# A change to a kernel

A Trainium2 kernel in raw Bass. Each change is traced through the code before it is run; then its result is given, and at the end why.

## The inputs

From the reference program:

~~~python
D_MODEL = 1024
BATCH = 1
SEQ = 256
DEPTH = 1
N_MIXERS = 2
N_ATTN_LAYERS = (DEPTH + N_MIXERS - 1) // N_MIXERS
N_FOURIER_LAYERS = DEPTH // N_MIXERS
N_DIFF_HEADS = 8
DIFF_HEAD_DIM = D_MODEL // N_DIFF_HEADS // 2
DIFF_V_DIM = 2 * DIFF_HEAD_DIM
Q_BLOCK = 128
N_FOURIER_GROUPS = 4
FOURIER_GROUP_DIM = D_MODEL // N_FOURIER_GROUPS
N_EXPERT_GROUPS = 4
EXPERTS_PER_GROUP = 4
N_EXPERTS = N_EXPERT_GROUPS * EXPERTS_PER_GROUP
EXPERT_TOP_K = 2
D_EXPERT = D_MODEL // 2
N_ADA = 6
ADA_INIT_SCALE = 0.5
EPS = 1e-6
N_ATTN_HEADS = 8
ATTN_HEAD_DIM = 64
KV_LATENT = 256
N_IDX_HEADS = 8
IDX_HEAD_DIM = 32
TOPK_MAX = 256
N_RWKV_HEADS = 8
RWKV_HEAD_DIM = 64
DECAY_LORA = 64
AAA_LORA = 64
GATE_LORA = 160
N_GROUPS = 4
EXPERTS_PER_GROUP_2 = 8
N_EXPERTS_2 = N_GROUPS * EXPERTS_PER_GROUP_2
D_EXPERT_2 = 512
TOP_K_EXPERTS = 2
NORM_EPS = 1e-6
GN_EPS = 64e-5
ATTN_W = N_ATTN_HEADS * ATTN_HEAD_DIM
RWKV_W = N_RWKV_HEADS * RWKV_HEAD_DIM
IDX_Q_W = N_IDX_HEADS * IDX_HEAD_DIM
def setup_inputs(seed=0):
    out = dict(first_inputs(seed))
    for name, value in second_inputs(seed + 1).items():
        if name != "x":
            out[name + "_2"] = value
    return out
def setup_inputs(seed=0):
    import zlib
    import numpy as np
    out = dict(_drawn_inputs(seed))
    spreads = {}
    factors = {'norm_mix': 6.666,
     'norm_ffn': 4.158,
     'attn_lam_q1': 3.155,
     'attn_lam_k1': 102.712,
     'attn_lam_q2': 6.639,
     'attn_lam_k2': 8.0,
     'attn_subln': 4.716,
     'router_group_b': 8.0,
     'router_expert_b': 7.964,
     'mix_norm_g_2': 4.313,
     'kv_norm_g_2': 28.621,
     'q_norm_g_2': 30.375,
     'k_norm_g_2': 32.938,
     'rwkv_w2_2': 5.41,
     'rwkv_a0_2': 7.459,
     'rwkv_k_k_2': 200.0,
     'rwkv_k_a_2': 8.0,
     'rwkv_ln_w_2': 200.0,
     'rwkv_ln_b_2': 197.439,
     'moe_norm_g_2': 14.388,
     'router_expert_bias_2': 32.474,
     'rwkv_w0_2': 2.686}
    for name, (base, spread) in spreads.items():
        noise = np.random.default_rng([zlib.crc32(name.encode()), seed]).standard_normal(out[name].shape)
        drawn = base * np.exp(spread * noise) if base else spread * noise
        out[name] = __import__('jax').numpy.asarray(drawn.astype(out[name].dtype))
    for name, factor in factors.items():
        out[name] = (out[name] * factor).astype(out[name].dtype)
    return out
~~~

## The kernel

This version passes the check below. Parts that the changes do not touch are left out, as marked.

~~~python
import math
from contextlib import ExitStack
import numpy as np
import concourse.bass as bass
from concourse import mybir
F32 = mybir.dt.float32
I32 = mybir.dt.int32
ALU = mybir.AluOpType
ACT = mybir.ActivationFunctionType
X = mybir.AxisListType.X
P = 128
S = 256
# ... lines 13 to 32 left out
def build(nc, inp, out, debug=None, until=99):
    ctx = ExitStack()
    with ctx:
# ... lines 36 to 38 left out
        def sem(name):
            if name not in sems:
                sems[name] = nc.alloc_semaphore(name)
            return sems[name]
# ... lines 43 to 71 left out
        before = sb("before", P)
# ... lines 73 to 94 left out
        def cell(i, kc=8, w=512):
            return ring[:, i * CELL:i * CELL + kc * w].rearrange("p (c n) -> p c n", c=kc)
        def w_cols(ap, a, b):
            return ap[:, a:b].rearrange("(c p) n -> p c n", p=P)
# ... lines 99 to 112 left out
        def load_perm(sp):
            vectors = (inp["norm_ffn"][0], inp["ada_b"][0, 3 * D:4 * D], inp["ada_b"][0, 4 * D:5 * D],
                       inp["moe_norm_g_2"][0], inp["ada_b_2"][0, 3 * D:4 * D], inp["ada_b_2"][0, 4 * D:5 * D])
# ... lines 116 to 136 left out
        def load_ada(sp, pieces_):
            for i in pieces_:
                if ada_earlier(i):
                    sp.wait_ge(sem(f"ada_used{ada_turn(i)}"), ada_earlier(i))
                if i < FIRST_ADA:
                    sp.dma_start(first_slot(i), inp["ada_w"][0][i * P:(i + 1) * P, 0:2 * D]).then_inc(sem(f"ada_loaded{i}"), 16)
                else:
                    sp.dma_start(side_slot(i), ada_source(inp["ada_w"][0], i // 4, i % 4)).then_inc(
# ... lines 145 to 166 left out
        def load_ada2(sp, k):
# ... lines 168 to 170 left out
            sp.dma_start(ada2_at(k), inp["ada_w_2"][0][k * P:(k + 1) * P, 2 * D:6 * D]).then_inc(sem(f"ada2_loaded{k % 2}"), 16)
# ... lines 172 to 191 left out
        def load_gate_bias(sp, dst):
            for i, m in enumerate((2, 5)):
                sp.dma_start(dst[:, i * D:(i + 1) * D], inp["ada_b_2"][0:1, m * D:(m + 1) * D]).then_inc(sem("g2_bias"), 16)
# ... lines 195 to 247 left out
            if apart:
                root(0)
                square(1)
            else:
                square(1)
                root(0)
            root(1)
        def rms_vector(v, n, t, out3, weight=None, name="xn_ready", perm=False):
            v.wait_ge(sem("ssq"), NT * n + t + 1)
            v.tensor_scalar(small[:, 10 + t:11 + t], small[:, 8 + t:9 + t], 1.0 / D, EPS, ALU.mult, ALU.add).then_inc(
                sem("ms_done"), 1)
            v.wait_ge(sem("root"), NT * n + t + 1)
            v_step(v.reciprocal(small[:, 14 + t:15 + t], small[:, 12 + t:13 + t]))
            if perm:
                ins = v.tensor_scalar(out3[:, t, :].rearrange("p (c q) -> p c q", c=KC),
                                      x3[:, t, :].rearrange("p (q c) -> p c q", c=KC),
                                      small[:, 14 + t:15 + t], None, ALU.mult)
            elif weight is None:
                ins = v.tensor_scalar(out3[:, t, :], x3[:, t, :], small[:, 14 + t:15 + t], None, ALU.mult)
            else:
                ins = v.scalar_tensor_tensor(out3[:, t, :], x3[:, t, :], small[:, 14 + t:15 + t], weight,
                                             ALU.mult, ALU.mult)
            ins.then_inc(sem(name), 1)
        def hT_tensor(pe, n, t):
            pe.wait_ge(sem("xn_ready"), NT * n + t + 1)
            for c in range(KC):
                o = (c % 2) * S + t * P
                last = pe.transpose(ps[4 + c // 2][:, o:o + P], xn3[:, t, c * P:(c + 1) * P], ident[:, :])
                if c % 2 and t == NT - 1:
                    last.then_inc(sem("hT_psum"), 1)
        def hT_args(n, c):
            m = 2 * (n % 2) * KC
            o = (c % 2) * S
            return hT[:, c, :], ps[4 + c // 2][:, o:o + S], modc[:, m + c:m + c + 1], modc[:, m + KC + c:m + KC + c + 1]
        HT_VECTOR, HT_SCALAR = (0, 1, 4, 5), (2, 3, 6, 7)
        def hT_vector(v, n):
            v.wait_ge(sem("modc_ready"), n + 1)
            for c in HT_VECTOR:
                v.wait_ge(sem("hT_psum"), 4 * n + c // 2 + 1)
                dst, src, scale, shift = hT_args(n, c)
                v.tensor_scalar(dst, src, scale, shift, ALU.mult, ALU.add).then_inc(sem("hT_done_v"), 1)
        def hT_scalar(act, n):
            act.wait_ge(sem("modc_ready"), (1, 2, 3, 4)[n])
            for c in HT_SCALAR:
                act.wait_ge(sem("hT_psum"), 4 * n + c // 2 + 1)
                dst, src, scale, shift = hT_args(n, c)
                act.activation(dst, src, ACT.Identity, scale=scale, bias=shift).then_inc(sem("hT_done_a"), 1)
        def hT_wait(eng, n, c=KC - 1):
            eng.wait_ge(sem("hT_done_v"), 4 * n + len([x for x in HT_VECTOR if x <= c]))
            a = len([x for x in HT_SCALAR if x <= c])
            if 4 * n + a:
                eng.wait_ge(sem("hT_done_a"), 4 * n + a)
        def router_width(ne):
            return 32 if 4 + ne <= 32 else 64
        def router_w(ne):
            w = router_width(ne)
            return tmp[:, 2048:2048 + KC * w].rearrange("p (c n) -> p c n", c=KC)
        part_logits = tmp[:, 3072:3072 + S]
        def router_pick(pool, ne):
            w = router_width(ne)
            p_step(pool.tensor_copy(unused[:, 0:4 + ne], ident[:, 0:4 + ne]))
            for j in range(1, P // w):
                ins = pool.tensor_tensor(unused[:, 0:4 + ne], unused[:, 0:4 + ne], ident[:, j * w:j * w + 4 + ne], ALU.add)
                if j < P // w - 1:
                    p_step(ins)
            ins.then_inc(sem("router_pick"), 1)
        def router_tensor(pe, k, ne):
            w, rw = router_width(ne), router_w(ne)
            tiles = P // w
            pe.wait_ge(sem(f"router{k}"), 64 if k == 0 else 48)
            for c in range(KC):
                hT_wait(pe, 2 * k + 1, c)
                j = c % tiles
                last = pe.matmul(ps[0][j * w:(j + 1) * w, 0:S], rw[:, c, :], hT[:, c, :], start=(c < tiles), stop=(c >= KC - tiles))
            last.then_inc(sem("part_psum"), 1)
            pe.wait_ge(sem("router_pick"), k + 1)
            pe.wait_ge(sem("part_out"), k + 1)
            for t in range(NT):
                last = pe.matmul(ps[t][:, 0:4 + ne], part_logits[:, t * P:(t + 1) * P], unused[:, 0:4 + ne], start=True, stop=True)
            last.then_inc(sem("logits"), 1)
# ... lines 328 to 333 stand in the diff
                    sem(f"m1_loaded{i}"), 16)
        MOE = [[inp["expert_w_gate"][0], inp["expert_w_up"][0], inp["expert_w_down"][0]],
               [inp["expert_w_gate_2"][0], inp["expert_w_up_2"][0], inp["expert_w_down_2"][0]]]
        def expert_cell(i):
            return cell(i) if i % 3 < 2 else cell(i, 4, 1024)
        def load_expert(sp, k, cells):
            for i in cells:
                sp.dma_start(ring[:, i * CELL:(i + 1) * CELL], MOE[k][i % 3][i // 3:i // 3 + 1, :, :].rearrange(
                    "o (p c) n -> p (o c n)", p=P)).then_inc(
                    sem(f"moe{k}_loaded{i}"), 16)
        rows_0 = acc[:, 0:512]
        N_ROWS_B = len(ROWS_B) + 6
        def start_sync(sp):
            for i, name in enumerate(("c", "c_2")):
                sp.dma_start(rowsC[8 * i:8 * i + 8, :], inp[name].rearrange("a (r n) -> (a r) n", n=P)).then_inc(
                    sem("c_loaded"), 16)
            load_ada(sp, range(1))
            sp.dma_start(x3, inp["x"][0].rearrange("(t p) d -> p t d", p=P)).then_inc(sem("x_loaded"), 16)
            load_ada(sp, range(1, 4))
            sp.wait_ge(sem("rows_zero"), 1)
            for name, n in ROWS_A:
# ... lines 355 to 361 stand in the diff
                sp.dma_start(rowsB[stB[name]:stB[name] + n, :], src.rearrange("(r n) -> r n", n=P)).then_inc(
                    sem("rowsB_loaded"), 16)
            for i, name in enumerate(("q_norm_g_2", "k_norm_g_2")):
                for h in range(2):
                    sp.dma_start(rowsB[nB + i:nB + i + 1, h * 64:(h + 1) * 64], inp[name]).then_inc(
                        sem("rowsB_loaded"), 16)
            mu = inp["rwkv_mu_2"].rearrange("a n -> (a n)")
            sp.dma_start(rowsB[MU0:MU0 + 14, :], mu[0:14 * P].rearrange("(r n) -> r n", n=P)).then_inc(
# ... lines 370 to 376 stand in the diff
            load_perm(sp)
        def start_pool(pool):
            p_step(pool.memset(ident[:, :], 0.0))
            pool.affine_select(out=ident[:, :], in_=ident[:, :], compare_op=ALU.not_equal, fill=1.0, base=0,
                               pattern=[[-1, P]], channel_multiplier=1).then_inc(sem("ident"), 1)
            pool.memset(rowsB, 0.0)
            pool.memset(rowsA, 0.0).then_inc(sem("rows_zero"), 1)
            pool.wait_ge(sem("rows_zero"), 1)
            p_step(pool.memset(ones[:, :], 1.0))
            p_step(pool.memset(headones[:, :], 1.0))
            p_step(pool.affine_select(out=before[:, :], in_=ones[:, :], compare_op=ALU.is_gt, fill=0.0, base=0,
                                      pattern=[[1, P]], channel_multiplier=-1))
            p_step(pool.memset(headones[0:64, 64:128], 0.0))
            p_step(pool.memset(headones[64:128, 0:64], 0.0))
            pool.iota(slot_ids[:, :], pattern=[[1, SLOTS]], base=0, channel_multiplier=0,
                      allow_small_or_imprecise_dtypes=True).then_inc(sem("const"), 1)
        def start_tensor(pe):
            pe.wait_ge(sem("ident"), 1)
            pe.wait_ge(sem("c_loaded"), 32)
            pe.transpose(ps[2][:, 0:16], rowsC, ident[0:16, 0:16]).then_inc(sem("c_psum"), 1)
            pe.wait_ge(sem("cond"), 1)
            for k in range(2):
                sum_first(pe, k)
            hT_tensor(pe, 0, 0)
            hT_tensor(pe, 0, 1)
            for k in range(2, 6):
                sum_first(pe, k)
            pe.wait_ge(sem("rowsA_loaded"), 16 * len(ROWS_A))
            pe.transpose(ps[0][:, 0:P], rowsA, ident[:, :]).then_inc(sem("colsA_psum"), 1)
            for k in range(6, 8):
                sum_first(pe, k)
            pe.wait_ge(sem("rows_0"), 1)
            for c in range(4):
                last = pe.transpose(ps[3][:, c * P:(c + 1) * P], rows_0[:, c * P:(c + 1) * P], ident[:, :])
            last.then_inc(sem("modc_psum"), 1)
        def start_scalar(act):
            act.wait_ge(sem("c_psum"), 1)
            act.activation(cond[:, :], ps[2][:, 0:16], ACT.Sigmoid).then_inc(sem("sig_c"), 1)
            rms_scalar(act, 0, xn_sb, ("x_loaded", 16, 16))
            act.wait_ge(sem("ada_used7"), 1)
            act.activation(rows_0, ps[1][:, :], ACT.Copy).then_inc(sem("rows_0"), 1)
        def start_vector(v):
            v.wait_ge(sem("sig_c"), 1)
            v.tensor_tensor(cond[:, :], cond[:, :], ps[2][:, 0:16], ALU.mult).then_inc(sem("cond"), 1)
            rms_vector(v, 0, 0, xn3)
            rms_vector(v, 0, 1, xn3)
            v.wait_ge(sem("colsA_psum"), 1)
            v_step(v.tensor_copy(colsA[:, 0:nA], ps[0][:, 0:nA]))
        H = 8
        U = H * NT
        qkT = tmp[:, :].rearrange("p (w h s) -> p w h s", w=2, h=H)
        v3 = xn3
        sub08 = qk_cols[:, 0:1]
        LAM_INIT = 0.8 - 0.6 * math.exp(0.0)
        sS = acc[:, 0:1536].rearrange("p (b n) -> p b n", b=3)
        aT = acc[:, 1536:2048].rearrange("p (b n) -> p b n", b=2)
        o_heads = side[:, 6144:8192]
        o3 = o_heads.rearrange("p (t d) -> p t d", t=NT)
        dist = (pos_t[:, 0:S], mask_t[:, 0:S])
        st_a = gate_t[:, 0:256]
        ADA_STEPS = (0, 2, 2, 0, 3, 3, 3, 2, 1)
        ada_at = [8 + sum(ADA_STEPS[:h]) for h in range(H + 2)]
        def fill_modc(v, count, vec_scale, vec_shift, ps_shift, ps_scale, norm_col, ada_shift, ada_scale):
            def shaped(a):
                return a.rearrange("p (j c) -> p j c", j=2) if len(ps_shift.shape) == 3 else a
            shift, scale = modc[:, vec_shift:vec_shift + KC], modc[:, vec_scale:vec_scale + KC]
            v_step(v.tensor_tensor(shaped(shift), ps_shift, shaped(ada_shift), ALU.add))
            v_step(v.tensor_tensor(shaped(scale), ps_scale, shaped(ada_scale), ALU.add))
            v.scalar_tensor_tensor(scale, scale, 1.0, norm_col, ALU.add, ALU.mult).then_inc(sem("modc_ready"), 1)
            v.wait_ge(sem("modc_ready"), count)
        def per_head(at, hs):
            return st_a[:, at:at + U].rearrange("p (t h) -> p t h", t=NT)[:, :, hs]
        def head_root(act, n, hs):
            act.wait_ge(sem("o_ms"), n + 1)
            act.activation(per_head(208, hs), per_head(224, hs), ACT.Sqrt).then_inc(sem("o_root"), 1)
        def norm_heads(v, n, hs):
            v.wait_ge(sem("o_sq"), U if n else U - 2)
            v.tensor_scalar(per_head(224, hs), per_head(128, hs), 1.0 / P, EPS, ALU.mult, ALU.add).then_inc(sem("o_ms"), 1)
            v.wait_ge(sem("o_root"), n + 1)
            v_step(v.reciprocal(per_head(240, hs), per_head(208, hs)))
            og = o_heads.rearrange("p (t h d) -> p t h d", t=NT, d=P)
            for t in range(NT):
                o_, r_ = og[:, t, hs, :], per_head(240, hs)[:, t, :]
                ins = v.tensor_tensor(o_, o_, r_.unsqueeze(2).broadcast_to((P, o_.shape[1], P)), ALU.mult)
            ins.then_inc(sem("o_normed"), 1)
        def gate_add(v, i, bank0):
            v.wait_ge(sem("gb_loaded"), 32)
            v.wait_ge(sem("g_psum"), i + 1)
            for n in range(2):
                a = g_b[:, i, n * 512:(n + 1) * 512]
                ins = v.tensor_tensor(a, ps[bank0 + n][:, :], a, ALU.add)
            ins.then_inc(sem("g_out"), 1)
        if True:
            def attention_sync(sp):
                load_ada(sp, range(8, 12))
                for i in (4, 5):
                    sp.wait_ge(sem(f"ada_used{i}"), 1)
                load_attn(sp, (1,))
                for i in (6, 7):
                    sp.wait_ge(sem(f"ada_used{i}"), 1)
                load_attn(sp, (3, 5))
                for i, m in enumerate((2, 5)):
                    sp.dma_start(g_b[:, i, :], inp["ada_b"][0:1, m * D:(m + 1) * D].broadcast_to((P, D))).then_inc(
                        sem("gb_loaded"), 16)
                load_ada(sp, range(12, 24))
                sp.wait_ge(sem("v_psum"), H // 2)
                sp.dma_start(cell(4), w_cols(inp["attn_w_out"][0], 0, 512)).then_inc(sem("wo1_loaded0"), 16)
                load_expert(sp, 0, (0, 2))
                sp.wait_ge(sem("v_psum"), H)
                sp.dma_start(cell(5), w_cols(inp["attn_w_out"][0], 512, 1024)).then_inc(sem("wo1_loaded1"), 16)
                load_expert(sp, 0, (1, 3))
            def attention_pool(pool):
                for t in range(NT):
                    last = pool.iota(dist[t], pattern=[[-1, S]], base=t * P, channel_multiplier=1,
                                     allow_small_or_imprecise_dtypes=True)
                    last.then_inc(sem("dist"), 1)
# ... lines 493 to 500 stand in the diff
                        last = pe.matmul(ps[6][:, w * S:(w + 1) * S], cell(2 * w + h // 4)[:, c, (h % 4) * P:(h % 4 + 1) * P],
                                         hT[:, c, :], start=(c == 0), stop=(c == KC - 1))
                    if half and w:
# ... lines 504 to 511 stand in the diff
                        last = pe.matmul(ps[7][:, t * P:(t + 1) * P], hT[:, c, t * P:(t + 1) * P],
                                         cell(4 + h // 4)[:, c, (h % 4) * P:(h % 4 + 1) * P],
                                         start=(c == 0), stop=(c == KC - 1))
                    if t:
                        last.then_inc(sem("v_psum"), 1)
                def scores(u):
                    h, t = u // NT, u % NT
                    if t == 0:
                        pe.wait_ge(sem("qk_out"), h + 1)
                    if u >= 2:
                        pe.wait_ge(sem("att_biased"), u - 1)
                    for w in range(2):
                        last = pe.matmul(ps[2 * (u % 2) + w][:, 0:S], qkT[w * 64:(w + 1) * 64, 0, h, t * P:(t + 1) * P],
                                         qkT[w * 64:(w + 1) * 64, 1, h, :], start=True, stop=True)
                    last.then_inc(sem("att_scores"), 1)
                def turn(u):
                    pe.wait_ge(sem("att_a"), u + 1)
                    if u:
                        pe.wait_ge(sem("att_aT"), u)
                    for k in range(2):
                        last = pe.transpose(ps[4][:, k * P:(k + 1) * P], sS[:, u % 3, k * P:(k + 1) * P], ident[:, :])
                    last.then_inc(sem("att_aT_psum"), 1)
                def av(u):
                    h = u // NT
                    pe.wait_ge(sem("att_aT"), u + 1)
                    pe.wait_ge(sem("v_out"), h + 1)
                    if u:
                        pe.wait_ge(sem("att_o"), u)
                    for k in range(2):
                        last = pe.matmul(ps[5][:, 0:P], aT[:, u % 2, k * P:(k + 1) * P],
                                         v3[:, k, h * P:(h + 1) * P], start=(k == 0), stop=(k == 1))
                    last.then_inc(sem("att_av"), 1)
                hT_wait(pe, 0)
                def rows_b():
                    pe.wait_ge(sem("rowsB_loaded"), 16 * N_ROWS_B)
                    pe.transpose(ps[5][:, 0:P], rowsB, ident[:, :]).then_inc(sem("colsB_psum"), 1)
                for h in range(H):
                    a, b = 2 * h - 2, 2 * h - 1
                    if h < H:
                        project_qk(h, 0, 0)
                    if h:
                        scores(a)
                    if h < H:
                        project_qk(h, 0, 1)
                    if h:
                        scores(b)
                    project_qk(h, 1, 0)
                    project_qk(h, 1, 1)
                    if h:
                        turn(a)
                    project_v(h, 0)
                    if h:
                        turn(b)
                        if h == 1:
                            pe.wait_ge(sem("colsB_done"), 1)
                        av(a)
                    project_v(h, 1)
                    if h:
                        av(b)
                    else:
                        rows_b()
                scores(U - 2)
                scores(U - 1)
                vec_ready(pe, 2)
                pe.wait_ge(sem("qk_out"), H)
                pe.wait_ge(sem("v_out"), H)
                ada_rows(pe, 2, 6, "g_psum")
                vec_ready(pe, 4)
                pe.wait_ge(sem("att_biased"), U - 1)
                ada_columns(pe, (3,), ps[1][:, 0:KC], "modc_psum", perm=True)
                turn(U - 2)
                ada_columns(pe, (4,), ps[1][:, KC:2 * KC], "modc_psum", perm=True)
                turn(U - 1)
                av(U - 2)
                av(U - 1)
            def attention_scalar(act):
                hT_scalar(act, 0)
                def exponentials(u):
                    act.wait_ge(sem("att_max"), u + 1)
                    for w in range(2):
# ... lines 592 to 732 left out
        def output_sync(sp):
            load_router(sp, 0, inp["router_group_w"][0], inp["router_expert_w"][0].rearrange("d g e -> d (g e)"),
                        inp["router_group_b"], inp["router_expert_b"].rearrange("a g e -> a (g e)"))
# ... lines 736 to 742 left out
        def output_tensor(pe):
# ... lines 744 to 758 left out
            for g in range(4):
# ... lines 760 to 764 left out
                for i, c in enumerate(OT_ORDER):
# ... lines 766 to 768 left out
                    last = pe.matmul(ps[g][:, :], oT[:, c, t * P:(t + 1) * P], cell(4 + n)[:, c, :],
# ... lines 770 to 813 left out
        def load_group(sp, quad, g, experts=(0, 4)):
            j, half = g % 6 // 2, g % 2
# ... lines 816 to 818 left out
            o = half * 2048
# ... lines 820 to 958 left out
        def experts_quads(afterwards):
# ... lines 960 to 994 left out
            def quads_tensor(pe):
                def gather(half):
                    for c in range(4 * half, 4 * half + 4):
                        for t in range(NT):
                            last = pe.matmul((gate_ps, up_ps)[half][:, (c % 4) * P:(c % 4 + 1) * P],
# ... lines 1000 to 1004 left out
                def project(i, g0, bank, gathered=None):
                    for half in range(2):
                        if gathered is not None:
                            pe.wait_ge(sem("q_gat_done"), gathered + half + 1)
                        group_ready(i, g0 + half)
                        w = group(g0 + half).rearrange("p (e c n) -> p e c n", e=4, c=4)
                        for c in range(4 * half, 4 * half + 4):
# ... lines 1012 to 1089 left out
            def quads_scalar(act):
                def take(half, count):
                    act.wait_ge(sem("q_gat_psum"), count)
                    for c in range(4 * half, 4 * half + 4):
                        last = act.activation(xg[:, c, :], (gate_ps, up_ps)[half][:, (c % 4) * P:(c % 4 + 1) * P],
# ... lines 1095 to 1241 left out
        def experts(k, ne, sides, afterwards):
# ... lines 1243 to 1310 left out
            def pairs_tensor(pe):
                def gather(half):
                    for c in range(4 * half, 4 * half + 4):
                        for t in range(NT):
                            last = pe.matmul((gate_ps, up_ps)[half][:, (c % 4) * P:(c % 4 + 1) * P],
# ... lines 1316 to 1392 left out
            def pairs_scalar(act):
                def take(half, count):
                    act.wait_ge(sem("gat_psum" + n), count)
                    for c in range(4 * half, 4 * half + 4):
                        last = act.activation(xg[:, c, :], (gate_ps, up_ps)[half][:, (c % 4) * P:(c % 4 + 1) * P],
# ... lines 1398 to 1454 left out
        def ada2_side(eng, it):
            ws, a = acc[:, 2 * D:4 * D], acc[:, 0:2 * D]
            if eng is nc.sync:
                if not isinstance(it, int) or it:
                    eng.wait_ge(sem("ada2_row_used"), it)
                eng.dma_start(ws, inp["ada_w_2"][0][bass.ds(it * P, P), 0:2 * D]).then_inc(sem("ada2_row_loaded"), 16)
# ... lines 1461 to 1464 left out
        def after_first(sp, last_pair):
            sp.dma_start(g_b[:, 0, :], inp["norm_final"].rearrange("(a n) -> a n", a=1).broadcast_to((P, D))).then_inc(
# ... lines 1467 to 1526 left out
        w_in = inp["w_in_2"][0]
# ... lines 1528 to 1595 left out
        def p2(i, kc=8, w=512):
            return cell(i % MIX_CELLS, kc, w)
# ... lines 1598 to 1615 left out
        kv_up = cell(5)[:, 0:4, :].rearrange("p (c m) n -> p c (m n)", c=2)
# ... lines 1617 to 1620 left out
        if True:
            def project_sync(sp):
                for i in range(2):
                    p2_load(sp, i, p2(i), w_cols(w_in, *pieces[i]))
                for r in range(4):
                    sp.dma_start(krep[:, :, r * 32:(r + 1) * 32], w_cols(w_in, 1024, 1056)).then_inc(sem("ki_loaded"), 16)
                sp.dma_start(wi_w, w_cols(w_in, 1056, 1064)).then_inc(sem("ki_loaded"), 16)
                sp.dma_start(kv_up, inp["w_kv_up_2"][0].rearrange("(c p) n -> p c n", p=P)).then_inc(sem("kv_up_loaded"), 16)
                p2_load(sp, 2, p2(2), w_cols(w_in, *pieces[2]))
                load_ada2(sp, 2)
                load_ada2(sp, 3)
                p2_load(sp, 3, p2(3), w_cols(w_in, *pieces[3]))
                load_ada2(sp, 4)
                sp.wait_ge(sem("pj_psum"), at("pj_q", 2))
                p2_load(sp, 4, p2(4), w_cols(w_in, *pieces[4]))
# ... lines 1636 to 1638 left out
                p2_load(sp, 5, p2(5)[:, :, 0:288], w_cols(w_in, *pieces[5]))
                sp.wait_ge(sem("pj_shift"), 4)
                sp.wait_ge(sem("lora_zero"), 1)
                p2_load(sp, LORA, lora[0:64, 0:512], inp["rwkv_w2_2"][0])
                p2_load(sp, LORA, lora[64:128, 0:512], inp["rwkv_a2_2"][0])
                p2_load(sp, LORA, lora[:, 512:1024], inp["rwkv_g2_2"][0][0:128, :])
                p2_load(sp, LORA, lora[0:32, 1024:1536], inp["rwkv_g2_2"][0][128:160, :])
# ... lines 1646 to 1788 left out
        def load_gates(sp, i):
            p2_load(sp, GATE0 + i, p2(GATE0 + i), w_cols(w_in, GA0 + i * 512, GA0 + (i + 1) * 512))
        gates_sb = p2(GATE0).rearrange("p (k t) (w n) -> p w k t n", t=NT, w=4)
        if True:
# ... lines 1793 to 1929 left out
            def sparse_vector(v):
# ... lines 1931 to 1949 left out
                for r in range(TOPK // 8):
# ... lines 1951 to 1956 left out
                    for x in BESIDE.get(r, ()):
                        if x == "k":
                            head_norm(v, sq6, 48, "k_act", "k", side[:, 0:1024])
                        elif isinstance(x, int):
# ... lines 1961 to 2168 left out
        branch_w = [cell(i, 4, 1024) for i in range(2)]
        QA, QTA, QB, QTB, PTA, PTB, OTM, UH = range(8)
        if True:
# ... lines 2172 to 2177 left out
            def recur_sync(sp):
                sp.wait_ge(sem("prep_act"), at("gate_out", 1))
                load_gates(sp, 3)
                for i, name in enumerate(("w_branch_attn_2", "w_branch_rwkv_2")):
                    sp.wait_ge(sem("side_gate"), 2 + 8 * (i + 1))
                    sp.dma_start(branch_w[i], inp[name][0].rearrange("(c p) n -> p c n", p=P)).then_inc(
# ... lines 2184 to 2379 left out
        out_w = [cell(2), side[:, CELL:2 * CELL].rearrange("p (c n) -> p c n", c=KC)]
        if True:
            def scan_sync(sp):
                sp.wait_ge(sem("side_gate"), 26)
                sp.dma_start(out_w[0], w_cols(inp["w_out_2"][0], 0, 512)).then_inc(sem("out_loaded0"), 16)
# ... lines 2385 to 2566 left out
        if True:
            def merge_sync(sp):
                sp.wait_ge(sem("attn_branch"), 8)
                sp.dma_start(out_w[1], w_cols(inp["w_out_2"][0], 512, 1024)).then_inc(sem("out_loaded1"), 16)
                load_router(sp, 1, inp["router_group_w_2"][0], inp["router_expert_w_2"][0], None, inp["router_expert_bias_2"])
# ... lines 2572 to 2578 left out
            def merge_tensor(pe):
                pe.wait_ge(sem("branch_loaded1"), 16)
                for m in range(8):
                    if m >= 4:
                        pe.wait_ge(sem("branch_out"), m - 3)
                    elif m == 1:
# ... lines 2585 to 2696 left out
def kernel(**inputs):
# ... lines 2698 to 2700 left out
    arrays, inp = {}, {}
    for name, value in inputs.items():
# ... lines 2703 to 2706 left out
        inp[name] = nc.dram_tensor("in_" + name, a.shape, mybir.dt.from_np(a.dtype), kind="ExternalInput").ap()
    out = nc.dram_tensor("out_x", OUT_SHAPE, F32, kind="ExternalOutput").ap()
    build(nc, inp, out)
    r = run_bass_kernel_spmd(nc, [arrays], core_ids=[0])
    return r.results[0]["out_x"]
~~~

## The check

Each version is built for the chip and then run in the instruction-level simulator with its race detector on. The run must end, and the outputs must be finite and agree with the reference within bounds. A version can fail by a data race, a semaphore race, a deadlock, NaN or inf, wrong values, a read of memory that it has not written, or a refusal by the build. The simulator fills memory that was never written with NaN and refuses most reads of bytes that still belong to an earlier tile.

## Change 1, to the kernel above

~~~diff
--- before.py
+++ after.py
@@ -328,6 +328,16 @@
         def router_scalar(act, k):
             act.wait_ge(sem("part_psum"), k + 1)
             act.activation(part_logits, ps[0][:, 0:S], ACT.Copy).then_inc(sem("part_out"), 1)
+        def load_attn_half(sp, cells, half):
+            for i in cells:
+                o = half * 256
+                sp.dma_start(cell(i)[:, :, o:o + 256], w_cols(inp["attn_w_in"][0], i * 512 + o, i * 512 + o + 256)).then_inc(
+                    sem(f"m1_second{i}" if half else f"m1_loaded{i}"), 16)
+        def attn_ready(pe, i, h):
+            if h % 4 == 0:
+                pe.wait_ge(sem(f"m1_loaded{i}"), 16)
+            if i in (0, 2, 4) and h % 4 == 2:
+                pe.wait_ge(sem(f"m1_second{i}"), 16)
         def load_attn(sp, cells):
             for i in cells:
                 sp.dma_start(cell(i), w_cols(inp["attn_w_in"][0], i * 512, (i + 1) * 512)).then_inc(
@@ -355,7 +365,7 @@
                 sp.dma_start(rowsA[stA[name]:stA[name] + n, :], inp[name].rearrange("a n -> (a n)").rearrange("(r n) -> r n", n=P)).then_inc(
                     sem("rowsA_loaded"), 16)
             load_ada(sp, range(4, 8))
-            load_attn(sp, (0, 2))
+            load_attn_half(sp, (0, 2, 4), 0)
             for name, n in ROWS_B:
                 src = inp[name]
                 src = src.rearrange("a h d -> (a h d)") if name == "rwkv_r_k_2" else src.rearrange("a n -> (a n)")
@@ -370,7 +380,7 @@
                 sem("rowsB_loaded"), 16)
             sp.dma_start(rowsB[MU0 + 14:MU0 + 15, 0:32], mu[14 * P:14 * P + 32].rearrange("(a n) -> a n", a=1)).then_inc(
                 sem("rowsB_loaded"), 16)
-            load_attn(sp, (4,))
+            load_attn_half(sp, (0, 2, 4), 1)
             for i, name in enumerate(("attn_lam_q1", "attn_lam_k1", "attn_lam_q2", "attn_lam_k2")):
                 sp.dma_start(lam_in[:, i, :], inp[name][0:1, :].broadcast_to((P, 64))).then_inc(
                     sem("lam_loaded"), 16)
@@ -493,8 +503,7 @@
             def attention_tensor(pe):
                 def project_qk(h, w, half):
                     if half == 0:
-                        if h % 4 == 0:
-                            pe.wait_ge(sem(f"m1_loaded{2 * w + h // 4}"), 16)
+                        attn_ready(pe, 2 * w + h // 4, h)
                         if h and w == 0:
                             pe.wait_ge(sem("qk_out"), h)
                     for c in range(4 * half, 4 * half + 4):
@@ -504,8 +513,7 @@
                         last.then_inc(sem("qk_psum"), 1)
                 def project_v(h, t):
                     if t == 0:
-                        if h % 4 == 0:
-                            pe.wait_ge(sem(f"m1_loaded{4 + h // 4}"), 16)
+                        attn_ready(pe, 4 + h // 4, h)
                         if h:
                             pe.wait_ge(sem("v_out"), h)
                     for c in range(KC):
~~~

### Trace

1. The hunks, in order.
 - Hunk 1 adds `load_attn_half` (DMA into columns `o:o+256` of `cell(i)`, semaphores `m1_loaded{i}` or `m1_second{i}`) and `attn_ready` (PE waits on them).
 - Hunk 2, in `start_sync`: `load_attn(sp, (0, 2))` becomes `load_attn_half(sp, (0, 2, 4), 0)`.
 - Hunk 3, in `start_sync`: `load_attn(sp, (4,))` becomes `load_attn_half(sp, (0, 2, 4), 1)`.
 - Hunk 4: the wait in `project_qk` becomes `attn_ready(pe, 2 * w + h // 4, h)`.
 - Hunk 5: the wait in `project_v` becomes `attn_ready(pe, 4 + h // 4, h)`.

2. Hunk 1, shapes. `cell(i)` is `ring[:, i * CELL:i * CELL + kc * w].rearrange("p (c n) -> p c n", c=kc)` with kc=8, w=512, so it is [128, 8, 512]. The slice `[:, :, o:o + 256]` is [128, 8, 256] with element steps 512 and 1 inside the partition. The source `w_cols(inp["attn_w_in"][0], i * 512 + o, i * 512 + o + 256)` is 256 columns rearranged `"(c p) n -> p c n"`, also [128, 8, 256].
 For i=0 the halves read columns 0..255 and 256..511. For i=2 they read 1024..1279 and 1280..1535. For i=4 they read 2048..2303 and 2304..2559. The old call read `i * 512` to `(i + 1) * 512`, so the two halves tile the same range and land at the same cell columns.
 Is the DMA legal? Its destination takes partitions from dim 0 and steps only inside the row, and it has a contiguous last dim of 1 KiB. Each partition has 8 runs, far from the 65,535 descriptors per engine given by the Trainium skill's DMA page. The operand is legal.

3. Hunk 1, semaphores. Trip half=0 gives `m1_loaded0`, `m1_loaded2`, `m1_loaded4` one increment of 16 each. Trip half=1 gives `m1_second0`, `m1_second2`, `m1_second4` one increment of 16 each. Could one half's partial completion fill the other half's wait? The skill warns of that for two DMAs in flight on one semaphore, but here each DMA has its own name, so 16 means that all of that half landed. Three names are new, made by `nc.alloc_semaphore(name)`. A NeuronCore has 256 semaphores, of which some are reserved; the total of names in use cannot be formed, since much of the kernel is left out. This remains a small open risk.

4. Hunk 2, when cell 4 is first written. The first half of cell 4 is now issued before the ROWS_B loads, where the whole cell was issued after them. Is there a wait between the two places that used to protect cell 4? The lines between are the `for name, n in ROWS_B` loop with its `dma_start`, the `q_norm_g_2`/`k_norm_g_2` loop, and the two `mu` DMAs. None holds a `wait_ge`. So the earlier issue loses no ordering: the last wait ahead of either place is `rows_zero`.
 Do the ada pieces share these cells? `first_slot` is left out. The later code waits on `ada_used4`, `ada_used5` before cell 1 and `ada_used6`, `ada_used7` before cells 3 and 5, and cells 0, 2 and 4 had no further wait at their old place. The set of waits ahead of each of the three cells is the same as before, so nothing was lost here.

5. Hunk 3, overwrite order between halves. The second half of each cell writes columns 256..511 of every c, and the first half writes 0..255. Per partition, for c=0 that is elements 0..255 against 256..511; for c=1 it is 512..767 against 768..1023; for c=7 it is 3584..3839 against 3840..4095. They are disjoint, so no order is needed between the two DMAs, which the skill says a shared queue would not supply anyway. Their bounding ranges interleave; might the detector judge by range? `project_sync` already writes four interleaved strips `krep[:, :, r * 32:(r + 1) * 32]` with no wait among them, so interleaved disjoint strips are accepted in that pattern.

6. Hunk 4, q and k heads by hand. The read is `cell(2 * w + h // 4)[:, c, (h % 4) * P:(h % 4 + 1) * P]`.
 - h=0, w=0: i=0, columns 0..127. `h % 4 == 0` waits `m1_loaded0` ≥ 16. w=1: i=2, waits `m1_loaded2`.
 - h=1: columns 128..255, still the first half. No new wait is needed on the same PE queue, since the wait at h=0 precedes.
 - h=2: columns 256..383. `i in (0, 2, 4) and h % 4 == 2` waits `m1_second0` for w=0 and `m1_second2` for w=1.
 - h=3: columns 384..511, covered by the wait at h=2.
 - h=4: i=1 and i=3, waiting `m1_loaded1` and `m1_loaded3`, which `load_attn(sp, (1,))` and `load_attn(sp, (3, 5))` raise by 16 through the kept whole-cell load.
 - h=6: i=1 and 3, not in the tuple; the whole cell was covered at h=4. h=7 likewise.
 `project_qk(h, w, 1)` always comes after `project_qk(h, w, 0)` in the head loop, so c=4..7 are covered too. For h=1 the PE may read columns 128..255 while the second half is still landing: the byte ranges differ as in step 5, and SBUF has separate DMA ports by the skill.

7. Hunk 5, v heads. `cell(4 + h // 4)[:, c, (h % 4) * P:(h % 4 + 1) * P]`: h=0 waits `m1_loaded4`, h=2 waits `m1_second4`, h=4 waits `m1_loaded5`, which the (3, 5) call raises. The wait sits at `t == 0`, and `project_v(h, 1)` follows `project_v(h, 0)`. At h=0, h=1 only columns 0..255 are read.

8. Reuse of the cells afterwards. Could `load_expert(sp, 0, (0, 2))` or the `attn_w_out` load into `cell(4)` overtake a second-half DMA? Both stand behind `sp.wait_ge(sem("v_psum"), H // 2)`, that is 4. The increment comes at `if t:` of each head, so 4 means `project_v(3, 1)` completed. By then PE had passed `m1_second0`, `m1_second2` and `m1_second4` at h=2, and all reads of heads 0..3 in these cells had been issued earlier on PE, whose matmuls complete in program order by the TensorE page. The write after write and the write after read are both ordered.

9. Deadlock. PE at h=2 waits for DMAs issued in `start_sync`. Between the first halves and the second halves SP meets no wait, so it does not need anything from PE's later heads. `attention_sync` then waits `ada_used4` to `ada_used7`, raised by `sum_first` work that PE finishes before the head loop, given that `modc_psum` follows `sum_first` for k up to 7 in `start_tensor`. The transfers of `rowsB` are merely placed between the halves; `rows_b()` still waits the same `16 * N_ROWS_B`, a count that did not change.

10. Weighing. No new access is left without its wait. The riskiest is the head 2 read of columns 256..383 of cells 0, 2 and 4, closed by `if i in (0, 2, 4) and h % 4 == 2:` with `m1_second{i}`; next is the earlier write of cell 4, closed by the absence of any wait between the old and new places. What stays open is the total of semaphores after three more, which cannot be counted, and any left-out reader of `m1_loaded`. The forecast is that the version passes.

Verdict before the run: it passes the check (chance of passing: 90 in 100).

### Result

The version passed the check. It also gave the right result on a Trainium2 chip.

## Why change 1 passed

A near version failed with a semaphore race:

~~~text
SemaphoreRace: PE (I-460) waits for semaphore $112 m1_loaded0 >= 16, which can be met by SP (I-69) (incremented it to 16) and also by SP (I-88) (incremented it to 32): on hardware the wait may pass after either.
~~~

From that version to this one:

~~~diff
--- before.py
+++ after.py
@@ -333,10 +333,10 @@
                 o = half * 256
                 sp.dma_start(cell(i)[:, :, o:o + 256], w_cols(inp["attn_w_in"][0], i * 512 + o, i * 512 + o + 256)).then_inc(
-                    sem(f"m1_loaded{i}"), 16)
+                    sem(f"m1_second{i}" if half else f"m1_loaded{i}"), 16)
         def attn_ready(pe, i, h):
-            if i % 2 == 0 and h % 4 in (0, 2):
-                pe.wait_ge(sem(f"m1_loaded{i}"), 16 + 8 * (h % 4))
-            elif h % 4 == 0:
+            if h % 4 == 0:
                 pe.wait_ge(sem(f"m1_loaded{i}"), 16)
+            if i in (0, 2, 4) and h % 4 == 2:
+                pe.wait_ge(sem(f"m1_second{i}"), 16)
         def load_attn(sp, cells):
             for i in cells:
~~~

The place most likely to break was the split load of one cell: two DMAs now fill `cell(0)`, `cell(2)` and `cell(4)`, and the PE must know which half has landed. The line that keeps it right is `sem(f"m1_second{i}" if half else f"m1_loaded{i}"), 16)`. Each half raises its own semaphore once, to 16, so `m1_loaded{i}` at 16 can only mean the first half. Heads 0 and 1 read columns 0 to 255 behind it; heads 2 and 3 read 256 to 511 behind `if i in (0, 2, 4) and h % 4 == 2:`.

In the near version both halves raised `m1_loaded{i}`, and the PE waited with `16 + 8 * (h % 4)`, that is 16 at h=0 and 32 at h=2. The message names the wait `m1_loaded0 >= 16`, met by SP (I-69) at 16 and also by SP (I-88) at 32. The two are likely the first- and second-half DMAs of cell 0.

The rule comes from the message and from the DMA skill page: two DMAs in flight on one semaphore can together fill a count before the earlier one has fully landed, so when both are in flight together and one is waited for alone, each needs its own semaphore. On a chip the near version could therefore have read stale weights (not run). The passing version was right on a chip.

The trace in hindsight. The forecast was right. Step 3 decided it: it asked whether one half's partial completion could fill the other's wait and closed that with separate names, the very fault of the near version.

Steps 6 to 8 recount correctly: head 2 reads columns 256 to 383 and waits `m1_second{i}`, and `v_psum` at 4 stands after head 3's `project_v(3, 1)`.

Step 4 rests partly on left-out lines (`first_slot`), step 5 on a similar pattern in `krep`, step 9 on the left-out `sum_first`. The pass settles for the simulator the doubts about three more semaphores and the interleaved strips; the chip result is a separate run and was right.

To carry over. When one load is split into two DMAs that are both in flight and a reader waits for one half alone, check that each half raises its own semaphore and that the first reader of each half waits on that half's name.
